# A change to a kernel

A Trainium2 kernel in Tile. Each change is traced through the code before it is run; then its result is given, and at the end why.

## The inputs

From the reference program:

~~~python
D_MODEL = 2048
BATCH = 1
SEQ = 256
DEPTH = 1
CHUNK = 64
CONV_WIDTH = 1024
CONV_K = 3
HG_HEADS = 8
HG_DK = 128
HG_DV = 128
HG_WIDTH = HG_HEADS * HG_DK
HG_CHUNK = 16
ATT_HEADS = 8
ATT_DH = 128
ATT_WIDTH = ATT_HEADS * ATT_DH
ATT_LEFT_CHUNKS = 8
BAND = ATT_LEFT_CHUNKS + 1
MAX_REL_DIST = 256
D_FF = 4 * D_MODEL
PLE_DIM = 256
N_BRANCH = 3
EPS = 1e-6
LB_FLOOR = 1e-30
MASK_VALUE = -1e30
IN_COLS = 3 * CONV_WIDTH + 4 * HG_WIDTH + 3 * ATT_WIDTH + N_BRANCH * D_MODEL
kernel_name = "hybrid_gated_conv_hgrn2_chunkattn_encoder"
_drawn_inputs = setup_inputs
def setup_inputs(seed: int = 0) -> dict:
    key = jax.random.key(seed)
    ks = jax.random.split(key, 20)
    f32 = jnp.float32
    def nrm(k, shape, scale):
        return jax.random.normal(k, shape, f32) * scale
    return {
        "x": nrm(ks[0], (BATCH, SEQ, D_MODEL), 1.0),
        "p": nrm(ks[1], (DEPTH, BATCH, SEQ, PLE_DIM), 1.0),
        "w_in": nrm(ks[2], (DEPTH, D_MODEL, IN_COLS), D_MODEL ** -0.5),
        "conv_w": nrm(ks[3], (DEPTH, CONV_K, CONV_WIDTH), CONV_K ** -0.5),
        "hg_lb_logits": nrm(ks[4], (DEPTH, HG_WIDTH), 0.5),
        "hg_norm_g": 1.0 + nrm(ks[5], (DEPTH, HG_DV), 0.02),
        "att_rel_bias": nrm(ks[6], (DEPTH, ATT_HEADS, 2 * MAX_REL_DIST + 1), 0.2),
        "w_branch": nrm(ks[7], (DEPTH, N_BRANCH, CONV_WIDTH, D_MODEL), CONV_WIDTH ** -0.5),
        "w_o": nrm(ks[8], (DEPTH, D_MODEL, D_MODEL), D_MODEL ** -0.5),
        "w_ff1": nrm(ks[9], (DEPTH, D_MODEL, D_FF), D_MODEL ** -0.5),
        "w_ff2": nrm(ks[10], (DEPTH, D_FF, D_MODEL), D_FF ** -0.5),
        "w_ple_in": nrm(ks[11], (DEPTH, PLE_DIM, D_MODEL), PLE_DIM ** -0.5),
        "w_ple_gate": nrm(ks[12], (DEPTH, D_MODEL, D_MODEL), D_MODEL ** -0.5),
        "g_mix": 1.0 + nrm(ks[13], (DEPTH, D_MODEL), 0.02),
        "g_ff": 1.0 + nrm(ks[14], (DEPTH, D_MODEL), 0.02),
        "g_ple": 1.0 + nrm(ks[15], (DEPTH, D_MODEL), 0.02),
        "g_final": 1.0 + nrm(ks[16], (D_MODEL,), 0.02),
    }
def setup_inputs(seed=0):
    import zlib
    import numpy as np
    out = dict(_drawn_inputs(seed))
    spreads = {}
    factors = {'hg_norm_g': 8.0, 'att_rel_bias': 4.234, 'g_ff': 3.489, 'g_ple': 8.0, 'g_final': 2.904}
    for name, (base, spread) in spreads.items():
        noise = np.random.default_rng([zlib.crc32(name.encode()), seed]).standard_normal(out[name].shape)
        drawn = base * np.exp(spread * noise) if base else spread * noise
        out[name] = __import__('jax').numpy.asarray(drawn.astype(out[name].dtype))
    for name, factor in factors.items():
        out[name] = (out[name] * factor).astype(out[name].dtype)
    return out
~~~

## The kernel

This version passes the check below. Parts that the changes do not touch are left out, as marked.

~~~python
from contextlib import ExitStack
import concourse.bass as bass
import concourse.tile as tile
from concourse import mybir
from concourse._compat import with_exitstack
F32 = mybir.dt.float32
F32R = mybir.dt.float32r
U32 = mybir.dt.uint32
AF = mybir.ActivationFunctionType
ALU = mybir.AluOpType
AX = mybir.AxisListType
P = 128
T = 256
D = 2048
NK = D // P
CW = 1024
DFF = 8192
PLE = 256
EPS = 1e-6
LB_FLOOR = 1e-30
MASK = -1e30
MAX_REL = 256
GH = 4
NFG = 4
FT = DFF // P // NFG
# ... lines 26 to 32 stand in the diff
    def tile_a(name, row, col, n):
        return [("a", name, row + 1024 * j, col) for j in range(n)]
# ... lines 35 to 42 stand in the diff
        for h in range(4 * g, 4 * g + 4):
            for c in (C_HQ, C_HF, C_HG):
                out += tile_a("w_in", 0, c + P * h, 2)
        for h in range(4 * g, 4 * g + 4):
            for c in (C_AQ, C_AK):
                out += tile_a("w_in", 0, c + P * h, 2)
        out += tile_b("w_in", C_AV + 512 * g)
# ... lines 50 to 79 stand in the diff
    wp = ctx.enter_context(tc.tile_pool(name="wp", bufs=5))
    big = ctx.enter_context(tc.tile_pool(name="big", bufs=1))
    ev = ctx.enter_context(tc.tile_pool(name="ev", bufs=3))
    acc = ctx.enter_context(tc.tile_pool(name="acc", bufs=4, space=bass.MemoryType.PSUM))
# ... lines 84 to 90 stand in the diff
    for _ in range(WARM):
        PE.matmul(wz[:, 0:P], zeros, zeros, start=True, stop=True)
# ... lines 93 to 105 stand in the diff
                if r == 0:
                    for k in range(4):
                        a, b = divmod(k, 2)
                        w = slice(512 * b, 512 * b + 512)
                        nc.sync.dma_start(self.raw[:, a, w], wst[0, :, 512 * k:512 * k + 512])
                        if k == 0:
                            nc.sync.dma_start(gn, gains)
                        load_x(k, 1)
                elif r < 4:
                    for j in range(2):
                        load_x(4 * r + 2 * j, 2)
                        nc.sync.dma_start(self.raw[:, j, :], wst[r, :, 1024 * j:1024 * j + 1024])
                else:
                    nc.sync.dma_start(self.raw, wst[r].rearrange("p (a b) -> p a b", a=2))
            self.n += 1
# ... lines 121 to 127 stand in the diff
                if r < 4:
                    k = 4 * r + 2 * half + j
                    split(XN[:, k, :], xr[:, k, :], g_mix[:, k:k + 1])
                S.activation(hi[:, w], raw[:, w], AF.Copy)
                tt(lo[:, w], raw[:, w], hi[:, w].bitcast(F32), ALU.subtract)
            return hi, lo
    XN = big.tile([P, NK, 512], F32R, name="XN", tag="b32")
    def load_x(k, n):
        nc.sync.dma_start(xr[:, k:k + n, :], xT[:, k:k + n, :])
    def split(dst, src, gain=None):
        if gain is None:
            S.activation(dst[:, 0:T], src, AF.Copy)
            tt(dst[:, T:2 * T], src, dst[:, 0:T].bitcast(F32), ALU.subtract)
        else:
            S.activation(dst[:, 0:T], src, AF.Copy, scale=gain)
            V.scalar_tensor_tensor(dst[:, T:2 * T], src, gain, dst[:, 0:T].bitcast(F32),
                                   op0=ALU.mult, op1=ALU.subtract)
    stream = Stream()
    nxt = stream.unit
    def mm_a(ps, unit, x, k0, nk=8, first=False, last=False, w0=0):
        hi, lo = unit
        for j in range(nk):
            w = slice(w0 + P * j, w0 + P * j + P)
            k = k0 + j
            PE.matmul(ps, hi[:, w], x[:, k, :], start=first and j == 0, stop=False,
                      skip_group_check=True)
            PE.matmul(ps[:, 0:T], lo[:, w], x[:, k, 0:T], start=False, stop=last and j == nk - 1,
                      skip_group_check=True)
    def joined(ps):
        t = ev.tile([P, T], F32, name="t")
        S.activation(t, ps[:, T:2 * T], AF.Copy)
        s = ev.tile([P, T], F32, name="s")
        tt(s, ps[:, 0:T], t, ALU.add)
        return s
    def prod_a(x, n=2):
        ps = acc.tile([P, 512], F32, name="ps")
        for j in range(n):
            mm_a(ps, nxt(), x, 8 * j, first=j == 0, last=j == n - 1)
            if j < n - 1:
                step()
        return joined(ps)
    def prods(x, n, mid=None):
        p0 = acc.tile([P, 512], F32, name="ps")
        p1 = acc.tile([P, 512], F32, name="ps")
        for j in range(2):
            mm_a(p0, nxt(), x, 8 * j, first=j == 0, last=j == 1)
            mm_a(p1, nxt(), x, 8 * j, first=j == 0, last=j == 1)
        if mid:
            mid()
        yield 0, joined(p0)
        yield 1, joined(p1)
        for i in range(2, n):
            yield i, prod_a(x)
    side = []
    def step():
# ... lines 183 to 208 stand in the diff
    masks = {H: cst.tile([P, 3, 32 // H], F32, name=f"mask{H}") for H in (2, 8, 32)}
    epst = cst.tile([P, 1], F32, name="epst")
    G.memset(ones_d, 1.0 / D)
    G.memset(epst, EPS)
    G.memset(ident, 1.0)
    G.affine_select(out=ident, in_=ident, compare_op=ALU.is_equal, fill=0.0, base=0,
                    pattern=[[-1, P]], channel_multiplier=1)
    def block_mask(m, step, lo, n):
        count = m.shape[1]
        G.memset(m, 1.0)
        G.affine_select(out=m, in_=m, compare_op=ALU.is_ge, fill=0.0, base=-lo,
                        pattern=[[-step, count]], channel_multiplier=1)
        G.affine_select(out=m, in_=m, compare_op=ALU.is_ge, fill=0.0, base=lo + n - 1,
                        pattern=[[step, count]], channel_multiplier=-1)
    block_mask(mask1, 2, 0, 1)
    for H, m in masks.items():
        for j in range(3):
            block_mask(m[:, j, :], 4 * H, j * H, H)
    rstd = cst.tile([P, T], F32, name="rstd")
    rcol = cst.tile([P, 2], F32, name="rcol")
    def norm1():
        for _ in range(NORM_AT):
            yield
        a = p1.tile([P, 4, T], F32, name="sq4", tag="aq")
        S.activation(a, xr[:, 0:4, :], AF.Square)
        for r in range(1, 4):
            yield
            b = p1.tile([P, 4, T], F32, name="sq4", tag=("ak", "av")[r % 2])
            S.activation(b, xr[:, 4 * r:4 * r + 4, :], AF.Square)
            tt(a, a, b, ALU.add)
        tt(a[:, 0:2], a[:, 0:2], a[:, 2:4], ALU.add)
        tt(a[:, 0], a[:, 0], a[:, 1], ALU.add)
        S.activation(rstd, mean_square(a[:, 0]), AF.Sqrt, bias=epst)
        V.reciprocal(rstd, rstd)
        yield
        pc = bgp.tile([P, 512], F32, name="bg")
        for t in range(2):
            PE.matmul(pc[:, t:t + 1], rstd[:, P * t:P * t + P], ones_d[:, 0:1], start=True, stop=True)
        S.activation(rcol, pc[:, 0:2], AF.Copy, scale=float(D // P))
    def mean_square(ss):
        pr = bgp.tile([P, 512], F32, name="bg")
        PE.matmul(pr[:, 0:T], ones_d, ss, start=True, stop=True)
        return pr[:, 0:T]
    yhg = big.tile([P, 8, 512], F32R, name="yhg", tag="b16", bufs=2)
    yat = big.tile([P, 8, 512], F32R, name="yat", tag="b16", bufs=2)
    p1 = tc.alloc_tile_pool(name="p1", bufs=1, reuse_waits="tile")
    def scaled(dst):
        tt(dst, prod_a(XN), rstd, ALU.mult)
        step()
    cw = cst.tile([P, 3, 8], F32, name="cw")
    lbl = cst.tile([P, 8], F32, name="lbl")
    ng = cst.tile([P, 1], F32, name="ng")
    lb = cst.tile([P, 8], F32, name="lb")
    le = cst.tile([P, 8], F32, name="le")
    lr = cst.tile([P, 8], F32, name="lr")
    lbf = cst.tile([P, 8], F32, name="lbf")
    oml = cst.tile([P, 8], F32, name="oml")
    def small_inputs():
        nc.sync.dma_start(cw, convw)
        nc.sync.dma_start(lbl, lblog)
        nc.sync.dma_start(ng, normg)
        tt(lb, lbl, lbl, ALU.subtract)
        S.activation(le, lb, AF.Exp)
        V.reciprocal(lr, le)
        tt(le, le, lr, ALU.mult)
        tt(lb, le, le, ALU.subtract)
        V.tensor_scalar(lbf, lb, LB_FLOOR, None, op0=ALU.max)
        V.tensor_scalar(oml, lb, -1.0, 1.0, op0=ALU.mult, op1=ALU.add)
    def hgrn(g, W, q, f, k, sg, v):
        n8 = 2 * GH
        AT = p1.tile([P, n8, P], F32, name="AT")
        X = p1.tile([P, GH, P], F32, name="X")
        G.memset(AT, 0.0)
        qa, ka, fa = (a.rearrange("p h t -> p (h t)") for a in (q, k, f))
        Wt = W.rearrange("p (h t) c -> p h t c", t=2)
        def scores(t):
            pl = bgp.tile([P, GH, T], F32, name="pl", bufs=1)
            for h in range(GH):
                PE.matmul(pl[:, h, 0:192], k[:, h, P * t:P * t + P], W[:, 2 * h + t, :],
                          start=True, stop=True)
            return pl, AT[:, GH * t:GH * t + GH, :]
        q2, k2, f2 = (a.rearrange("p (n two) -> p n two", two=2) for a in (qa, ka, fa))
        tt(q.rearrange("p h (t c) -> p h t c", t=2), Wt[:, :, :, 0:P],
           f.rearrange("p h (t c) -> p h t c", t=2), ALU.mult)
        S.activation(W[:, :, P:192], q2[:, :, 1].rearrange("p (c n) -> p c n", n=64), AF.Copy)
        yield
        yield
        id_b = ident.bitcast(U32)[:, None, :].to_broadcast([P, GH, P])
        m_b = mask1.bitcast(U32)[:, None, :].to_broadcast([P, GH, 64])
        for t in range(2):
            pl, at = scores(t)
            V.copy_predicated(at, id_b, pl[:, :, 0:P])
            V.copy_predicated(at.rearrange("p h (n two) -> p h n two", two=2)[:, :, :, 1], m_b,
                              pl[:, :, P:192])
            if t == 0:
                yield
        tt(q2[:, :, 1], q2[:, :, 1], f2[:, :, 0], ALU.mult)
        tt(k2[:, :, 0], k2[:, :, 0], f2[:, :, 1], ALU.mult)
        tot = p1.tile([P, GH * T // 2], F32, name="tot2")
        tt(tot, f2[:, :, 0], f2[:, :, 1], ALU.mult)
        for H in (2, 8, 32):
# ... lines 310 to 313 left out
            def over(a, m):
                return a.to_broadcast([P, a.shape[1], m, H])
            S.activation(W6[:, :, 0:2, :], q4[:, :, 1:3, :], AF.Copy)
            S.activation(W6[:, :, 3, :], q4[:, :, 3, :], AF.Copy)
            tt(W6[:, :, 2::3, :], q4[:, :, 2:4, :], over(t4[:, :, 1:3, None], 2), ALU.mult)
            tt(W6[:, :, 4, :], W6[:, :, 5, :], t4[:, :, 1:2].to_broadcast([P, n, H]), ALU.mult)
            if H < 32:
                u = p1.tile([P, n, 2], F32, name=f"u{H}")
                nt = p1.tile([P, n], F32, name=f"tot{4 * H}")
                tt(u[:, :, 1], t4[:, :, 2], t4[:, :, 3], ALU.mult)
                tt(u[:, :, 0], t4[:, :, 1], u[:, :, 1], ALU.mult)
                tt(nt, t4[:, :, 0], u[:, :, 0], ALU.mult)
            else:
                u = p1.tile([P, n, 2], F32, name=f"u{H}")
                tt(u[:, :, 1], t4[:, :, 2], t4[:, :, 3], ALU.mult)
                tt(u[:, :, 0], t4[:, :, 1], u[:, :, 1], ALU.mult)
            yield
            yield
            mk = masks[H].bitcast(U32)
            for t in range(2):
                pl, at = scores(t)
                a4 = at.rearrange("p h (b j i) -> p h b j i", j=4, i=H)
                p6 = pl[:, :, 0:192].rearrange("p h (b j i) -> p h b j i", j=6, i=H)
                for j, (tq, sk) in enumerate(((1, 0), (2, 1), (2, 0), (3, 2), (3, 0), (3, 1))):
                    m = mk[:, sk, None, :, None].to_broadcast([P, GH, nb, H])
                    V.copy_predicated(a4[:, :, :, tq, :], m, p6[:, :, :, j, :])
                if t == 0:
                    yield
            ks = slice(0, n, 2) if H == 32 else slice(0, n)
            qs = slice(1, n, 2) if H == 32 else slice(0, n)
            tt(q4[:, qs, 1:4, :], W6[:, qs, 0:5:2, :], over(t4[:, qs, 0:1, None], 3), ALU.mult)
            tt(k4[:, ks, 2, :], k4[:, ks, 2, :],
               t4[:, ks, 3:4].to_broadcast([P, k4[:, ks].shape[1], H]), ALU.mult)
            tt(k4[:, ks, 0:2, :], k4[:, ks, 0:2, :], over(u[:, ks, :, None], 2), ALU.mult)
            if H < 32:
                tot = nt
        yield
        pl = bgp.tile([P, GH, P], F32, name="bg")
        for h in range(GH):
            PE.matmul(pl[:, h, :], k[:, h, 0:P], q[:, h, P:T], start=True, stop=True)
        S.activation(X, pl, AF.Copy)
        yield
        yield
        os = p1.tile([P, 2, GH, P], F32, name="os", tag="W")
        ms = p1.tile([P, 2, GH], F32, name="ms")
        for t in range(2):
            po = bgp.tile([P, GH, P], F32, name="bg")
            for h in range(GH):
                v0, v1 = (v[:, u, P * h:P * h + P] for u in range(2))
                if t:
                    PE.matmul(po[:, h, :], X[:, h, :], v0, start=True, stop=False)
                    PE.matmul(po[:, h, :], AT[:, GH + h, :], v1, start=False, stop=True)
                else:
                    PE.matmul(po[:, h, :], AT[:, h, :], v0, start=True, stop=True)
            for h in range(GH):
                S.activation(os[:, t, h, :], po[:, h, :], AF.Square, accum_out=ms[:, t, h:h + 1])
            S.activation(ms[:, t, :], ms[:, t, :], AF.Sqrt, scale=1.0 / P, bias=epst)
            V.reciprocal(ms[:, t, :], ms[:, t, :])
            for h in range(GH):
                S.activation(os[:, t, h, :], po[:, h, :], AF.Copy, scale=ms[:, t, h:h + 1])
            yield
        for t in range(2):
            c = slice(P * t, P * t + P)
            pt = bgp.tile([P, GH, P], F32, name="bg")
            for h in range(GH):
                PE.transpose(pt[:, h, :], os[:, t, h, :], ident)
            y = k[:, :, c]
            V.scalar_tensor_tensor(y, pt, ng, sg[:, :, c], op0=ALU.mult, op1=ALU.mult)
            hi = yhg[:, GH * g:GH * g + GH, c]
            S.activation(hi, y, AF.Copy)
            tt(yhg[:, GH * g:GH * g + GH, T + P * t:T + P * t + P], y, hi.bitcast(F32),
               ALU.subtract)
            yield
    def attention(h, q, k, sT):
        yield
        scale = P ** -0.5
        bias = p1.tile([P, T], F32, name="bias", bufs=2)
        nc.sync.dma_start(bias, relb[h])
        G.memset(bias[0:64, 192:256], MASK)
        ps = bgp.tile([P, 512], F32, name="bg")
        PE.matmul(ps[:, 0:P], q[:, 0:P], k[:, 0:P], start=True, stop=True)
        PE.matmul(ps[:, P:384], q[:, P:T], k, start=True, stop=True)
        s = p1.tile([P, 384], F32, name="s_at", bufs=2)
        V.scalar_tensor_tensor(s[:, 0:P], ps[:, 0:P], scale, bias[:, P:T], op0=ALU.mult,
                               op1=ALU.add)
        V.scalar_tensor_tensor(s[:, P:384], ps[:, P:384], scale, bias, op0=ALU.mult,
                               op1=ALU.add)
        st = p1.tile([P, 8], F32, name="st", bufs=2)
        for i, (a, b) in enumerate(((0, P), (P, 384))):
            V.tensor_reduce(st[:, i:i + 1], s[:, a:b], axis=AX.X, op=ALU.max, negate=True)
            S.activation(s[:, a:b], s[:, a:b], AF.Exp, bias=st[:, i:i + 1],
                         accum_out=st[:, 2 + i:3 + i])
        V.reciprocal(st[:, 4:6], st[:, 2:4])
        for i, (a, b) in enumerate(((0, P), (P, 384))):
            S.activation(s[:, a:b], s[:, a:b], AF.Copy, scale=st[:, 4 + i:5 + i])
        yield
        yield
        yield
        pt = bgp.tile([P, 512], F32, name="bg")
        for i in range(3):
            PE.transpose(pt[:, P * i:P * i + P], s[:, P * i:P * i + P], ident)
        S.activation(sT, pt[:, 0:384], AF.Copy)
    side.append(norm1())
    for g in range(2):
        hv = p1.tile([P, 2, 512], F32, name="hv")
        hq = p1.tile([P, GH, T], F32, name="hq")
        hw = p1.tile([P, 2 * GH, 192], F32, name="W")
        hf = p1.tile([P, GH, T], F32, name="hf")
        hk = p1.tile([P, GH, T], F32, name="hk")
        hs = p1.tile([P, GH, T], F32, name="hs")
        prod_b(XN, hv)
        if g == 0:
            small_inputs()
        for j in range(GH):
            h = GH * g + j
            tt(hw[:, 2 * j:2 * j + 2, 0:P], prod_a(XN).rearrange("p (t c) -> p t c", t=2),
               rstd.rearrange("p (t c) -> p t c", t=2), ALU.mult)
            step()
            z = ev.tile([P, T], F32, name="z")
            scaled(z)
            S.activation(hf[:, j, :], z, AF.Sigmoid)
            V.tensor_scalar(hf[:, j, :], hf[:, j, :], oml[:, h:h + 1], lbf[:, h:h + 1],
                            op0=ALU.mult, op1=ALU.add)
            S.activation(hk[:, j, :], z, AF.Sigmoid, scale=-1.0)
            V.tensor_scalar(hk[:, j, :], hk[:, j, :], oml[:, h:h + 1], None, op0=ALU.mult)
            z = ev.tile([P, T], F32, name="z")
            scaled(z)
            S.activation(hs[:, j, :], z, AF.Sigmoid)
            tt(hs[:, j, :], hs[:, j, :], z, ALU.mult)
        side.append(hgrn(g, hw, hq, hf, hk, hs, hv))
        av = p1.tile([P, 2, 512], F32, name="av")
        aq = p1.tile([P, GH, T], F32, name="aq")
        ak = p1.tile([P, GH, T], F32, name="ak")
        aw = p1.tile([P, GH, 384], F32, name="aw")
        for j in range(GH):
            scaled(aq[:, j, :])
            scaled(ak[:, j, :])
            side.append(attention(GH * g + j, aq[:, j, :], ak[:, j, :], aw[:, j, :]))
        prod_b(XN, av)
        while side:
            step()
        for j in range(GH):
            po = bgp.tile([P, 512], F32, name="bg")
            v0, v1 = (av[:, t, P * j:P * j + P] for t in range(2))
            PE.matmul(po[:, 0:T], v0, aw[:, j, 0:T], start=True, stop=False,
                      skip_group_check=True)
            PE.matmul(po[:, P:T], v1, aw[:, j, T:384], start=False, stop=True,
                      skip_group_check=True)
            split(yat[:, GH * g + j, :], po[:, 0:T])
    p1.release()
    p2 = tc.alloc_tile_pool(name="p2", bufs=1, reuse_waits="tile")
    ycv = p2.tile([P, 8, 512], F32R, name="ycv")
    for i in range(8):
        u = p2.tile([P, T + 2], F32, name="u", bufs=2)
        y = p2.tile([P, T], F32, name="y", bufs=2)
        cc = p2.tile([P, T], F32, name="cc", bufs=2)
        G.memset(u[:, 0:2], 0.0)
        scaled(cc)
        scaled(u[:, 2:T + 2])
        tt(u[:, 2:T + 2], u[:, 2:T + 2], cc, ALU.mult)
        V.tensor_scalar(y, u[:, 2:T + 2], cw[:, 2, i:i + 1], None, op0=ALU.mult)
        V.scalar_tensor_tensor(y, u[:, 1:T + 1], cw[:, 1, i:i + 1], y, op0=ALU.mult, op1=ALU.add)
        V.scalar_tensor_tensor(y, u[:, 0:T], cw[:, 0, i:i + 1], y, op0=ALU.mult, op1=ALU.add)
        cb = p2.tile([P, T], F32, name="cb", bufs=2)
        scaled(cb)
# ... lines 479 to 649 stand in the diff
    from concourse.bass_utils import run_bass_kernel_spmd
    a = {k: np.asarray(v) for k, v in inputs.items()}
    w = {k: a[k].reshape(-1, a[k].shape[-1]) for k in
         ("w_in", "w_branch", "w_o", "w_ff1", "w_ff2", "w_ple_in", "w_ple_gate")}
    us = units()
    assert len(us) % 2 == 0
    wst = np.empty((len(us) // 2, P, 2, 1024), np.float32)
    for n, (kind, name, *at) in enumerate(us):
        m, dst = w[name], wst[n // 2, :, n % 2, :]
# ... lines 659 to 680 stand in the diff
        "relb": np.ascontiguousarray(a["att_rel_bias"][0][
            :, MAX_REL + P + np.arange(P)[:, None] - np.arange(T)[None, :]]),
# ... lines 683 to 691 stand in the diff
~~~

## The check

Each version is built for the chip and then run in the instruction-level simulator with its race detector on. The run must end, and the outputs must be finite and agree with the reference within bounds. A version can fail by a data race, a semaphore race, a deadlock, NaN or inf, wrong values, a read of memory that it has not written, or a refusal by the build. The simulator fills memory that was never written with NaN and refuses most reads of bytes that still belong to an earlier tile. Tile gives a tile its slot at its first write; tiles of one tag take their slots in the order in which the code first writes them, while other ready work may be reordered; a deadlock over slots is found when the kernel is built.

## Change 1, to the kernel above

~~~diff
--- before.py
+++ after.py
@@ -26,7 +26,8 @@
 PLE_AT = 1
 WARM = 8
 NORM_AT = 5
-LAST = 3
+NC = D // 512
+TURN_AT = 2
 C_CB, C_CC, C_CH, C_HQ, C_HF, C_HI, C_HG, C_AQ, C_AK, C_AV = [1024 * i for i in range(10)]
 C_GA, C_GB, C_GC = 10240, 12288, 14336
 def units():
@@ -35,8 +36,8 @@
     def pair_a(name, row, c0, c1):
         return [("a", name, row, c0), ("a", name, row, c1),
                 ("a", name, row + 1024, c0), ("a", name, row + 1024, c1)]
-    def tile_b(name, col):
-        return [("b", name, 256 * j, col) for j in range(8)]
+    def tile_b(name, col, row=0, n=8):
+        return [("b", name, row + 256 * j, col) for j in range(n)]
     out = []
     for g in range(2):
         out += tile_b("w_in", C_HI + 512 * g)
@@ -50,30 +51,26 @@
     for i in range(8):
         for c in (C_CC, C_CH, C_CB):
             out += tile_a("w_in", 0, c + P * i, 2)
-    for i in range(16):
+    for c in range(NC):
         for j in range(3):
-            out += tile_a("w_in", 0, (C_GA, C_GB, C_GC)[j] + P * i, 2)
-        for j in range(3):
-            out += tile_a("w_branch", j * CW, P * i, 1)
-    out += pair_a("w_o", 0, 0, P)
-    for i in range(2, 16):
-        out += tile_a("w_o", 0, P * i, 2)
+            out += tile_b("w_in", (C_GA, C_GB, C_GC)[j] + 512 * c)
+            out += tile_b("w_branch", 512 * c, j * CW, 4)
+    for c in range(NC):
+        out += tile_b("w_o", 512 * c)
     for f in range(NFG):
         out += pair_a("w_ff1", 0, f * 2048, f * 2048 + P)
         for i in range(2, FT):
             out += tile_a("w_ff1", 0, f * 2048 + P * i, 2)
-        out += pair_a("w_ff2", f * 2048, 0, P)
-        for i in range(2, 16):
-            out += tile_a("w_ff2", f * 2048, P * i, 2)
-            if f == PLE_AT and i % 4 == 2:
-                out.append(("p", "w_ple_in", 128 * (i - 2)))
-    out += pair_a("w_ple_gate", 0, 0, P)
-    for i in range(2, 16):
-        out += tile_a("w_ple_gate", 0, P * i, 2)
+        for c in range(NC):
+            out += tile_b("w_ff2", 512 * c, f * 2048)
+            if f == PLE_AT:
+                out += tile_b("w_ple_in", 512 * c, 0, 1)
+    for c in range(NC):
+        out += tile_b("w_ple_gate", 512 * c)
     return out
 @with_exitstack
-def encoder_kernel(ctx: ExitStack, tc: tile.TileContext, xT, pT, wst, gains, convw, lblog, normg,
-                   relb, out):
+def encoder_kernel(ctx: ExitStack, tc: tile.TileContext, xT, xtok, pT, wst, gains, gfin, convw, lblog,
+                   normg, relb, out):
     nc = tc.nc
     V, S, G, PE = nc.vector, nc.scalar, nc.gpsimd, nc.tensor
     cst = ctx.enter_context(tc.tile_pool(name="cst", bufs=1))
@@ -84,7 +81,7 @@
     bgp = ctx.enter_context(tc.tile_pool(name="bgp", bufs=2, space=bass.MemoryType.PSUM))
     def tt(out_, a, b, op):
         V.tensor_tensor(out_, a, b, op=op)
-    gn = cst.tile([P, 4, NK], F32, name="gn")
+    gn = cst.tile([P, 3, NK], F32, name="gn")
     zeros = cst.tile([P, P], F32, name="zeros")
     V.memset(zeros, 0.0)
     wz = bgp.tile([P, 512], F32, name="bg")
@@ -93,13 +90,13 @@
     warm = cst.tile([P, 2], F32, name="warm")
     V.memset(warm, 1.0)
     S.activation(warm[:, 0:1], warm[:, 1:2], AF.Copy)
-    g_mix, g_ff, g_ple, g_fin = (gn[:, j, :] for j in range(4))
+    g_mix, g_ff, g_ple = (gn[:, j, :] for j in range(3))
     xr = big.tile([P, NK, T], F32, name="xr", tag="b16", bufs=2)
     class Stream:
         def __init__(self):
             self.n = 0
             self.raw = None
-        def unit(self, hi=None):
+        def unit(self, hi=None, lo=None):
             r, half = divmod(self.n, 2)
             if half == 0:
                 self.raw = wp.tile([P, 2, 1024], F32, name="raw", bufs=3)
@@ -121,7 +118,8 @@
             raw = self.raw[:, half, :]
             if hi is None:
                 hi = wp.tile([P, 1024], F32R, name="hi")
-            lo = wp.tile([P, 1024], F32R, name="lo")
+            if lo is None:
+                lo = wp.tile([P, 1024], F32R, name="lo")
             m = 2 if r < 4 else 1
             for j in range(m):
                 w = slice(1024 // m * j, 1024 // m * (j + 1))
@@ -183,26 +181,42 @@
         for it in side[:]:
             if next(it, StopIteration) is StopIteration:
                 side.remove(it)
+    def mm_b(ps, unit, x, k0, t, first=False, last=False, sums=False):
+        hi, lo = unit
+        for j in range(2):
+            k = k0 + j
+            w = slice(512 * j, 512 * j + 512)
+            xh = x[:, k, P * t:P * t + P]
+            xl = x[:, k, T + P * t:T + P * t + P]
+            PE.matmul(ps, xh, hi[:, w], start=first and j == 0, stop=False)
+            PE.matmul(ps, xh, lo[:, w], start=False, stop=False)
+            PE.matmul(ps, xl, hi[:, w], start=False, stop=last and j == 1)
+    def prod_t(x, n=8):
+        ps = [acc.tile([P, 512], F32, name="ps") for _ in range(2)]
+        for u in range(n):
+            unit = nxt()
+            for t in range(2):
+                mm_b(ps[t], unit, x, 2 * u, t, first=u == 0, last=u == n - 1)
+            step()
+        return ps
     def prod_b(x, dst):
-        ps = [acc.tile([P, 512], F32, name="ps") for _ in range(2)]
-        for u in range(8):
-            hi, lo = nxt()
-            for j in range(2):
-                k = 2 * u + j
-                w = slice(512 * j, 512 * j + 512)
-                for t in range(2):
-                    xh = x[:, k, P * t:P * t + P]
-                    xl = x[:, k, T + P * t:T + P * t + P]
-                    PE.matmul(ps[t], xh, hi[:, w], start=k == 0, stop=False)
-                    PE.matmul(ps[t], xh, lo[:, w], start=False, stop=False)
-                    PE.matmul(ps[t], xl, hi[:, w], start=False, stop=k == NK - 1)
-            step()
+        ps = prod_t(x)
         def evacuate():
             yield
             yield
             for t in range(2):
                 S.activation(dst[:, t, :], ps[t], AF.Copy, scale=rcol[:, t:t + 1])
         side.append(evacuate())
+    def turn(src, c, put):
+        for _ in range(TURN_AT):
+            yield
+        for q in range(2):
+            pt = bgp.tile([P, 2, T], F32, name="bg")
+            for b in range(2):
+                for t in range(2):
+                    PE.transpose(pt[:, b, P * t:P * t + P],
+                                 src[t][:, P * (2 * q + b):P * (2 * q + b) + P], ident)
+            put(4 * c + 2 * q, pt)
     ident = cst.tile([P, P], F32, name="ident")
     ones_d = cst.tile([P, P], F32, name="ones_d")
     mask1 = cst.tile([P, 64], F32, name="mask1")
@@ -479,171 +493,136 @@
         tt(y, y, cb, ALU.mult)
         split(ycv[:, i, :], y)
     M = p2.tile([P, NK, 512], F32R, name="M")
-    for i in range(NK):
-        sg = []
-        for j in range(3):
-            z = p2.tile([P, T], F32, name=f"g{j}", tag=("cc", "cb", "y")[j], bufs=2)
-            scaled(z)
-            S.activation(z, z, AF.Sigmoid)
-            sg.append(z)
+    def put_m(k, pt):
+        hi = M[:, k:k + 2, 0:T]
+        S.activation(hi, pt, AF.Copy)
+        tt(M[:, k:k + 2, T:2 * T], pt, hi.bitcast(F32), ALU.subtract)
+    hh = None
+    for c in range(NC):
+        m = [p2.tile([P, 512], F32, name="m", bufs=4) for _ in range(2)]
         for j, y in enumerate((ycv, yhg, yat)):
-            tt(sg[j], prod_a(y, 1), sg[j], ALU.mult)
-            if j:
-                tt(sg[0], sg[0], sg[j], ALU.add)
-        split(M[:, i, :], sg[0])
-    hh = big.tile([P, NK, T], F32, name="hh", tag="b16", bufs=2)
-    for r in range(2):
-        nc.sync.dma_start(hh[:, 8 * r:8 * r + 8, :], xT[:, 8 * r:8 * r + 8, :])
+            ps = prod_t(XN)
+            sg = [p2.tile([P, 512], F32, name="sg", bufs=3) for _ in range(2)]
+            for t in range(2):
+                S.activation(sg[t], ps[t], AF.Sigmoid, scale=rcol[:, t:t + 1])
+            ps = prod_t(y, 4)
+            for t in range(2):
+                if j == 0:
+                    tt(m[t], ps[t], sg[t], ALU.mult)
+                else:
+                    tt(sg[t], ps[t], sg[t], ALU.mult)
+                    tt(m[t], m[t], sg[t], ALU.add)
+        side.append(turn(m, c, put_m))
+    hh = big.tile([P, 2, D], F32, name="hh", tag="b16", bufs=2)
+    for t in range(2):
+        nc.sync.dma_start(hh[:, t, :], xtok[:, t, :])
     XF = big.tile([P, NK, 512], F32R, name="XF", tag="b32")
-    def add_square(ss, src, first):
-        if first:
-            S.activation(ss, src, AF.Square)
-        else:
-            q = ev.tile([P, T], F32, name="sq")
-            S.activation(q, src, AF.Square)
-            tt(ss, ss, q, ALU.add)
-    ss = cst.tile([P, T], F32, name="ss")
-    for i, s in prods(M, NK):
-        tt(hh[:, i, :], hh[:, i, :], s, ALU.add)
-        split(XF[:, i, :], hh[:, i, :], g_ff[:, i:i + 1])
-        add_square(ss, hh[:, i, :], i == 0)
+    junk = cst.tile([P, 512], F32, name="junk")
+    def put_split(dst, gain):
+        def put(k, pt):
+            for b in range(2):
+                split(dst[:, k + b, :], pt[:, b, :], gain[:, k + b:k + b + 1])
+        return put
+    def chunk(c, t):
+        return hh[:, t, 512 * c:512 * c + 512]
+    def add_square(ss, c, t):
+        S.activation(junk, chunk(c, t), AF.Square, accum_out=ss[:, t, c:c + 1])
+    def mean_rows(dst, ss, t):
+        V.tensor_reduce(dst[:, t:t + 1], ss[:, t, :], axis=AX.X, op=ALU.add)
+        V.tensor_scalar(dst[:, t:t + 1], dst[:, t:t + 1], 1.0 / D, EPS, op0=ALU.mult, op1=ALU.add)
+    ss = cst.tile([P, 2, NC], F32, name="ss")
+    for c in range(NC):
+        ps = prod_t(M)
+        for t in range(2):
+            tt(chunk(c, t), ps[t], chunk(c, t), ALU.add)
+        side.append(turn([chunk(c, t) for t in range(2)], c, put_split(XF, g_ff)))
+        for t in range(2):
+            add_square(ss, c, t)
     p2.release()
-    r2 = cst.tile([P, T], F32, name="r2")
-    def norm2():
-        V.tensor_scalar(r2, mean_square(ss), EPS, None, op0=ALU.add)
-        V.reciprocal(r2, r2)
+    r2 = cst.tile([P, 2], F32, name="r2")
+    for t in range(2):
+        mean_rows(r2, ss, t)
+    V.reciprocal(r2, r2)
     p3 = tc.alloc_tile_pool(name="p3", bufs=1, reuse_waits="tile")
     A = p3.tile([P, FT, 512], F32R, name="A")
     pr = p3.tile([P, 2, T], F32, name="pr")
     nc.sync.dma_start(pr, pT)
+    gf = p3.tile([P, D], F32, name="gf")
+    nc.sync.dma_start(gf, gfin.to_broadcast([P, D]))
     PX = p3.tile([P, 2, 512], F32R, name="PX")
     for k in range(2):
         split(PX[:, k, :], pr[:, k, :])
-    pe = big.tile([P, NK, T], F32, name="pe", tag="b16", bufs=2)
-    def embed(c):
-        un = nxt()
-        for j in range(4):
-            if j < 2:
-                ps = bgp.tile([P, 512], F32, name="bg")
-            else:
-                if j == 2:
-                    p2 = bgp.tile([P, 2, 512], F32, name="pl", bufs=1)
-                ps = p2[:, j - 2, :]
-            mm_a(ps, un, PX, 0, nk=2, first=True, last=True, w0=T * j)
-            t = ev.tile([P, T], F32, name="t")
-            S.activation(t, ps[:, T:2 * T], AF.Copy)
-            tt(pe[:, 4 * c + j, :], ps[:, 0:T], t, ALU.add)
+    pe = big.tile([P, 2, D], F32, name="pe", tag="b16", bufs=2)
+    XG = None
     for f in range(NFG):
-        for i, s in prods(XF, FT, None if f else norm2):
+        for i, s in prods(XF, FT):
             u = ev.tile([P, T], F32, name="z")
             V.scalar_tensor_tensor(u, s, 0.0, s, op0=ALU.max, op1=ALU.mult)
             split(A[:, i, :], u)
-        for i, s in prods(A, NK):
-            tt(s, s, r2, ALU.mult)
-            tt(hh[:, i, :], hh[:, i, :], s, ALU.add)
+        if f == NFG - 1:
+            XG = big.tile([P, NK, 512], F32R, name="XG", tag="b32")
+        for c in range(NC):
+            ps = prod_t(A)
+            for t in range(2):
+                V.scalar_tensor_tensor(chunk(c, t), ps[t], r2[:, t:t + 1], chunk(c, t),
+                                       op0=ALU.mult, op1=ALU.add)
             if f == NFG - 1:
-                if i == 0:
-                    XG = big.tile([P, NK, 512], F32R, name="XG", tag="b32")
-                split(XG[:, i, :], hh[:, i, :], g_ple[:, i:i + 1])
-                add_square(ss, hh[:, i, :], i == 0)
-            if f == PLE_AT and i % 4 == 2:
-                embed(i // 4)
-    def norm3():
-        S.activation(rstd, mean_square(ss), AF.Sqrt, bias=epst)
-        V.reciprocal(rstd, rstd)
-    HG = p3.tile([P, NK, T], F32, name="HG")
-    ss2 = cst.tile([P, T], F32, name="ss2")
-    def gated(i, s, h=slice(0, T)):
-        S.activation(s, s, AF.Sigmoid)
-        tt(s, s, pe[:, i, h], ALU.mult)
-        tt(hh[:, i, h], hh[:, i, h], s, ALU.add)
-    for i, s in prods(XG, NK - LAST, norm3):
-        tt(s, s, rstd, ALU.mult)
-        gated(i, s)
-        add_square(ss2, hh[:, i, :], i == 0)
-        S.activation(HG[:, i, :], hh[:, i, :], AF.Copy, scale=g_fin[:, i:i + 1])
-    his = p3.tile([P, 2 * LAST, 1024], F32R, name="his", tag="A")
-    pss = [acc.tile([P, 512], F32, name="ps") for _ in range(LAST)]
-    halves = [slice(0, P), slice(P, T)]
-    XG2 = XG.rearrange("p k (two t) -> p k two t", two=2)
-    for m in range(LAST):
-        for u in range(2):
-            hi, lo = nxt(his[:, 2 * m + u, :])
-            for j in range(8):
-                k = 8 * u + j
-                PE.matmul(pss[m][:, 0:T], lo[:, P * j:P * j + P], XG[:, k, 0:T], start=k == 0,
-                          stop=False, skip_group_check=True)
-    rms = cst.tile([P, 2], F32, name="rms")
-    rc = cst.tile([P, 2], F32, name="rc")
-    sqs = {}
-    rfs = []
-    def main_part(n, m):
-        h = halves[n]
-        dst = pss[m].rearrange("p (two t) -> p two t", two=2)[:, :, h]
-        for k in range(NK):
-            u, j = divmod(k, 8)
-            PE.matmul(dst, his[:, 2 * m + u, P * j:P * j + P], XG2[:, k, :, h], start=False,
-                      stop=k == NK - 1, skip_group_check=True)
-    def finish(n, m):
-        i, h = NK - LAST + m, halves[n]
-        t = ev.tile([P, P], F32, name="t")
-        s = ev.tile([P, P], F32, name="s")
-        S.activation(t, pss[m][:, T + P * n:T + P * n + P], AF.Copy)
-        tt(s, pss[m][:, h], t, ALU.add)
-        tt(s, s, rstd[:, h], ALU.mult)
-        gated(i, s, h)
-        q = sqs[n, m] = ev.tile([P, P], F32, name="sq")
-        if m < LAST - 1:
-            S.activation(q, hh[:, i, h], AF.Square)
-        else:
-            tt(q, hh[:, i, h], hh[:, i, h], ALU.mult)
-            S.activation(warm[:, 0:1], s[:, 0:1], AF.Sqrt, scale=0.0)
-    def sums(n, ms):
-        if 0 in ms:
-            rfs.append(bgp.tile([P, 512], F32, name="bg"))
-            PE.matmul(rfs[n][:, P:P + 1], ss2[:, halves[n]], ones_d[:, 0:1], start=True, stop=False)
-        for m in ms:
-            PE.matmul(rfs[n][:, P:P + 1], sqs[n, m], ones_d[:, 0:1], start=False,
-                      stop=m == LAST - 1)
-    def factor(n):
-        S.activation(rms[:, n:n + 1], rfs[n][:, P:P + 1], AF.Sqrt, bias=epst)
-        if n == 0:
-            S.activation(warm[:, 0:1], rms[:, 0:1], AF.Sigmoid, scale=0.0)
-        V.reciprocal(rc[:, n:n + 1], rms[:, n:n + 1])
-        dg = ev.tile([P, P], F32, name="z")
-        V.tensor_scalar(dg, ident, rc[:, n:n + 1], float(D), op0=ALU.mult, op1=ALU.mult)
-        PE.matmul(rfs[n][:, 0:P], ones_d, dg, start=True, stop=True)
-    def write(n, parts):
-        h, i = halves[n], 0
-        for c, w in parts:
-            i0 = i
-            for _ in range(c):
-                if i < NK - LAST:
-                    o = HG[:, i:i + w, h]
-                    tt(o, o, rfs[n][:, None, 0:P].to_broadcast([P, w, P]), ALU.mult)
-                else:
-                    V.scalar_tensor_tensor(HG[:, i, h], hh[:, i, h], g_fin[:, i:i + 1],
-                                           rfs[n][:, 0:P], op0=ALU.mult, op1=ALU.mult)
-                i += w
-            nc.sync.dma_start(out[:, i0:i, h], HG[:, i0:i, h])
-    for m in range(LAST):
-        main_part(0, m)
-        finish(0, m)
-    sums(0, range(LAST - 1))
-    main_part(1, 0)
-    sums(0, [LAST - 1])
-    finish(1, 0)
-    main_part(1, 1)
-    factor(0)
-    finish(1, 1)
-    for m in range(2, LAST):
-        main_part(1, m)
-        finish(1, m)
-    sums(1, range(LAST))
-    factor(1)
-    write(0, ((8, 1), (4, 1), (4, 1)))
-    write(1, ((1, 3), (1, 5), (1, 5), (3, 1)))
+                side.append(turn([chunk(c, t) for t in range(2)], c, put_split(XG, g_ple)))
+                for t in range(2):
+                    add_square(ss, c, t)
+            if f == PLE_AT:
+                ps = prod_t(PX, 1)
+                for t in range(2):
+                    S.activation(pe[:, t, 512 * c:512 * c + 512], ps[t], AF.Copy)
+    r3 = cst.tile([P, 2], F32, name="r3")
+    ss2 = cst.tile([P, 2, NC], F32, name="ss2")
+    rf = cst.tile([P, 2], F32, name="rf")
+    def inverse_rms(dst, ss, t):
+        mean_rows(dst, ss, t)
+        S.activation(dst[:, t:t + 1], dst[:, t:t + 1], AF.Sqrt)
+        V.reciprocal(dst[:, t:t + 1], dst[:, t:t + 1])
+    def gated(c, t, ps):
+        sg = ev.tile([P, 512], F32, name="sg", bufs=2)
+        S.activation(sg, ps, AF.Sigmoid, scale=r3[:, t:t + 1])
+        tt(sg, sg, pe[:, t, 512 * c:512 * c + 512], ALU.mult)
+        tt(chunk(c, t), chunk(c, t), sg, ALU.add)
+        add_square(ss2, c, t)
+    def write(t):
+        c = NC - 1
+        V.scalar_tensor_tensor(chunk(c, t), chunk(c, t), rf[:, t:t + 1], gf[:, 512 * c:D],
+                               op0=ALU.mult, op1=ALU.mult)
+        nc.sync.dma_start(out[:, t, 512 * c:D], chunk(c, t))
+        for i in range(c):
+            if i % 2:
+                V.tensor_scalar(chunk(i, t), chunk(i, t), rf[:, t:t + 1], None, op0=ALU.mult)
+            else:
+                S.activation(chunk(i, t), chunk(i, t), AF.Copy, scale=rf[:, t:t + 1])
+            nc.sync.dma_start(out[:, t, 512 * i:512 * i + 512], chunk(i, t))
+    for t in range(2):
+        inverse_rms(r3, ss, t)
+    for c in range(NC - 1):
+        ps = prod_t(XG)
+        for t in range(2):
+            gated(c, t, ps[t])
+            tt(chunk(c, t), chunk(c, t), gf[:, 512 * c:512 * c + 512], ALU.mult)
     p3.release()
+    p4 = tc.alloc_tile_pool(name="p4", bufs=1, reuse_waits="tile")
+    his = p4.tile([P, 8, 1024], F32R, name="his")
+    los = p4.tile([P, 8, 1024], F32R, name="los")
+    ps = [acc.tile([P, 512], F32, name="ps") for _ in range(2)]
+    us = []
+    for u in range(8):
+        us.append(nxt(his[:, u, :], los[:, u, :]))
+        mm_b(ps[0], us[u], XG, 2 * u, 0, first=u == 0, last=u == 7)
+    gated(NC - 1, 0, ps[0])
+    for u in range(8):
+        mm_b(ps[1], us[u], XG, 2 * u, 1, first=u == 0, last=u == 7)
+    inverse_rms(rf, ss2, 0)
+    write(0)
+    gated(NC - 1, 1, ps[1])
+    inverse_rms(rf, ss2, 1)
+    write(1)
+    p4.release()
 def kernel(**inputs):
     import numpy as np
     import concourse.bacc as bacc
@@ -659,22 +638,23 @@
         if kind == "a":
             r, c = at
             dst.reshape(P, 8, P)[:] = m[r:r + 1024, c:c + P].reshape(8, P, P).transpose(1, 0, 2)
-        elif kind == "b":
+        else:
             r, c = at
             dst.reshape(P, 2, 512)[:] = m[r:r + 256, c:c + 512].reshape(2, P, 512).transpose(1, 0, 2)
-        else:
-            (c,) = at
-            dst.reshape(P, 4, 2, P)[:] = m[:, c:c + 512].reshape(2, P, 4, P).transpose(1, 2, 0, 3)
     def feature_major(m, n):
         return np.ascontiguousarray(m.reshape(T, n, P).transpose(2, 1, 0))
+    def token_major(m):
+        return np.ascontiguousarray(m.reshape(2, P, -1).transpose(1, 0, 2))
     def per_partition(v, n):
         return v.reshape(n, P).T
     arrays = {
         "xT": feature_major(a["x"][0], NK),
+        "xtok": token_major(a["x"][0]),
         "pT": feature_major(a["p"][0, 0], 2),
         "wst": wst.reshape(-1, P, 2048),
         "gains": np.ascontiguousarray(np.stack(
-            [per_partition(a[k].reshape(-1), NK) for k in ("g_mix", "g_ff", "g_ple", "g_final")], 1)),
+            [per_partition(a[k].reshape(-1), NK) for k in ("g_mix", "g_ff", "g_ple")], 1)),
+        "gfin": a["g_final"].reshape(1, D),
         "convw": np.ascontiguousarray(np.stack([per_partition(a["conv_w"][0, j], 8) for j in range(3)], 1)),
         "lblog": np.ascontiguousarray(per_partition(a["hg_lb_logits"][0], 8)),
         "normg": np.ascontiguousarray(a["hg_norm_g"][0].reshape(P, 1)),
@@ -683,9 +663,9 @@
     }
     nc = bacc.Bacc("TRN2", target_bir_lowering=False, num_devices=1)
     args = [nc.dram_tensor(k, v.shape, F32, kind="ExternalInput").ap() for k, v in arrays.items()]
-    out = nc.dram_tensor("out", (P, NK, T), F32, kind="ExternalOutput").ap()
+    out = nc.dram_tensor("out", (P, 2, D), F32, kind="ExternalOutput").ap()
     with tile.TileContext(nc) as tc:
         encoder_kernel(tc, *args, out)
     r = run_bass_kernel_spmd(nc, [arrays], core_ids=[0])
     o = r.results[0]["out"]
-    return np.ascontiguousarray(o.transpose(2, 1, 0)).reshape(1, T, D)
+    return np.ascontiguousarray(o.transpose(1, 0, 2)).reshape(1, T, D)
~~~

### Trace

1. Hunks in order.
- Constants: `LAST` goes; `NC = 4` and `TURN_AT = 2` arrive.
- `units()`: gate, branch, `w_o`, `w_ff2`, `w_ple_in` and `w_ple_gate` units become kind "b".
- Signature gains `xtok` and `gfin`; `gn` shrinks to 3 rows.
- `unit` accepts `lo`.
- `mm_b`, `prod_t` and `turn` are new; `turn` uses tag `bg`.
- Mix phase: p2 tags `m` (bufs 4) and `sg` (bufs 3); `M` is filled through `side`.
- `hh` and `pe` become [P,2,D], tag `b16`; `XF` is filled through `side`; `junk`, `ss`, `r2` are in `cst`.
- FF phase: `gf` in p3; `XG` is filled through `side`.
- Tail: p4 with `his` and `los`; ev tag `sg` (bufs 2).
- Host: packing, `xtok`, `gfin`, output layout.

2. Do the units match their consumption? For one mix chunk: 3 × (8 gate + 4 branch) = 36, and the loop takes `prod_t(XN)` then `prod_t(y, 4)` for each j, the same order. `w_o`: 8 per chunk. Each f: 32 `w_ff1` units, with the first four in `pair_a` order as `prods` takes them, then 8 `w_ff2` per chunk, plus one `w_ple_in` at f = 1. The gate takes 3 × 8 through `prod_t`, then 8 through `nxt(his, los)`. The counts agree, and all new groups have even totals (144, 32, 256 + 4, 32).

3. PSUM space: `acc` has 4 banks, `bg` 2, and `pl` 4096 B = 2, for 8 in total. `turn`'s `pt` is 2 × 256 × 4 = 2048 B, exactly one bank. `prod_t` holds two `ps` tiles, so two pairs fit in four slots. Each group in `mm_b` starts only at u = 0, j = 0, and every group has its own bank. The four transposes of `turn` write separate columns and do not accumulate. No fault here.

4. Operand legality. `V.scalar_tensor_tensor(chunk, ps[t], r2, chunk)` has one PSUM tensor, one SBUF tensor and an SBUF pointer scalar. The Trainium skill's PSUM page allows VectorE one tensor input from PSUM. `put_m` subtracts an SBUF tensor from a PSUM one, again a single PSUM input. `junk` is written and never read. `turn` transposes F32 into F32 PSUM. These hold.

5. Is `M` written before its reads? The turn for c = 3 is appended after the last `prod_t(y, 4)`. `prod_t(M)` calls `step()` after each unit: the first two calls meet the two yields, and the third, after u = 2, writes k = 12..15. Unit 6 is the first to read k = 12. The order in the code is right. `XG` is alike: its c = 3 turn runs after u = 2 of the first `prod_t(XG)`.

6. Is `XF` written before its reads? Its consumer is `prods`, not `prod_t`. For c = 3 of `prod_t(M)`, the turn is appended after all eight steps. What follows is `add_square`, `p2.release()`, `mean_rows`, the p3 tiles, then `prods(XF, FT)`.

Its first loop is `mm_a(p0, nxt(), x, 8 * j, ...)`, `mm_a(p1, ...)` for j = 0, 1, with no `step()`; `mid` is None. At j = 1 it reads k = 8..15. `XF[:, 12:16, :]` is written only by the c = 3 turn, which needs three steps. The first comes inside `prod_a` at i = 2, the second at i = 3, the third at i = 4. So the products for i = 0..3 read `XF[:, 12:16]` before anything writes it under that name. The `b32` slot held `XN`, so those bytes still belong to an earlier tile. This is a certain fault if the build completes.

7. SBUF room. Growth is large and every printed pool is known, so the total per partition during p2 can be formed in bytes.
- `wp`: raw 3 × 8192 = 24576; hi 5 × 4096 = 20480; lo 20480. Sum 65536.
- `big`: b32 16 × 512 × 4 = 32768; b16 2 × 16384 = 32768. Sum 65536.
- `ev`: t, s, z at 3 × 1024 each = 9216; new `sg` 2 × 2048 = 4096. Sum 13312.
- `p2`: ycv 16384; M 32768; u 2 × 1032; y, cc, cb 2 × 1024 each = 6144; m 4 × 2048 = 8192; sg 3 × 2048 = 6144. Sum 71696.

Without `cst` this is 65536 + 65536 + 13312 + 71696 = 216080. The Trainium skill's SBUF page gives 224 KiB active less 16 KiB of descriptor scratch, about 208 KiB = 212992. The sum is already 3088 over.

8. Within 5 KiB the rest has to be added. `cst`: gn 192, zeros 512, ident 512, ones_d 512, mask1 256, rstd 1024, junk 2048, and the three masks, `cw`, `lb` and its kin under 1 KiB. That makes about 5.5 KiB, so the total is near 221700, over by about 8.5 KiB.

Could anything overlap? `wp`, `big`, `ev` and `cst` are entered for the whole kernel; p1 is released before p2, and p3 comes after. `ycv`, `yhg`, `yat`, `XN` and `M` are all live in the mix loop. The tags `m` and `sg` replace no p2 tag, because u, y, cc and cb stay.

9. Does the same arithmetic accept the passing version? Its p2 is 57360, `ev` is 12288 (with `sq`), `cst` is about 7 KiB: 65536 + 65536 + 12288 + 57360 + ~7000 = about 207700, below 212992. So the limit and the sum are consistent with the kernel that builds. For p4, `his` and `los` take 65536: 65536 × 3 + 13312 + ~5500 = about 215400, also over the limit.

10. Remaining places. `m` with 4 slots: chunk c + 2 reuses chunk c's pair, whose turn ended in chunk c + 1. `sg` with three slots frees each slot after its multiply for j = 0, and after the add that follows it for j = 1 and 2. `hh` takes the slot of `yhg` and `pe` that of `yat`, both last read in the mix loop. `r3` reads `ss` after its last `add_square`. `write(0)` touches only t = 0 rows. The host transposes agree with [P,2,D]. None of these fails.

11. Weighing. Two faults stand. The pools of the p2 phase, and again of the p4 phase, need more than the usable 208 KiB, which the build meets before any instruction runs. The read of `XF[:, 12:16]` ahead of its turn would be refused in the simulator on every schedule. Should the allocator have more room than the stated 208 KiB, that read still stands as a fault. The forecast is a refusal by the build for lack of space, with the unwritten read as the second candidate.

Verdict before the run: the build refuses it (chance of passing: 3 in 100).

### Result

The version was refused by the build.

~~~text
ValueError: Not enough space for pool "p2" with 70.0625 kb per partition, max_allocated=0 in MemoryType.SB. There was 61.0625 kb per partition left
  Pool allocated at kernel.py:478
  line 668, in kernel: encoder_kernel(tc, *args, out)
~~~

## Trying a fix

Steps 7 to 9 found this: "p2" asks 70.0625 KiB, 61.0625 is left, a 9 KiB gap; p4's 64 KiB misses too. The patch also closes step 6's `XF` read, and the read of `gf` in `write` after `p3.release()`, which step 10 passed over.

~~~diff
--- before.py
+++ after.py
@@ -500,8 +500,8 @@
     hh = None
     for c in range(NC):
-        m = [p2.tile([P, 512], F32, name="m", bufs=4) for _ in range(2)]
+        m = [p2.tile([P, 512], F32, name="m", tag=("y", "cb")[t], bufs=2) for t in range(2)]
         for j, y in enumerate((ycv, yhg, yat)):
             ps = prod_t(XN)
-            sg = [p2.tile([P, 512], F32, name="sg", bufs=3) for _ in range(2)]
+            sg = [p2.tile([P, 512], F32, name="sg", tag="cc", bufs=2) for _ in range(2)]
             for t in range(2):
                 S.activation(sg[t], ps[t], AF.Sigmoid, scale=rcol[:, t:t + 1])
@@ -554,4 +554,6 @@
         split(PX[:, k, :], pr[:, k, :])
     pe = big.tile([P, 2, D], F32, name="pe", tag="b16", bufs=2)
+    while side:
+        step()
     XG = None
     for f in range(NFG):
@@ -583,5 +585,5 @@
         V.reciprocal(dst[:, t:t + 1], dst[:, t:t + 1])
     def gated(c, t, ps):
-        sg = ev.tile([P, 512], F32, name="sg", bufs=2)
+        sg = p3.tile([P, 512], F32, name="sg", bufs=2)
         S.activation(sg, ps, AF.Sigmoid, scale=r3[:, t:t + 1])
         tt(sg, sg, pe[:, t, 512 * c:512 * c + 512], ALU.mult)
@@ -606,12 +608,9 @@
             gated(c, t, ps[t])
             tt(chunk(c, t), chunk(c, t), gf[:, 512 * c:512 * c + 512], ALU.mult)
-    p3.release()
-    p4 = tc.alloc_tile_pool(name="p4", bufs=1, reuse_waits="tile")
-    his = p4.tile([P, 8, 1024], F32R, name="his")
-    los = p4.tile([P, 8, 1024], F32R, name="los")
+    his = p3.tile([P, 8, 1024], F32R, name="his", tag="A")
     ps = [acc.tile([P, 512], F32, name="ps") for _ in range(2)]
     us = []
     for u in range(8):
-        us.append(nxt(his[:, u, :], los[:, u, :]))
+        us.append(nxt(his[:, u, :], his[:, 4 + u, :]) if u < 4 else nxt())
         mm_b(ps[0], us[u], XG, 2 * u, 0, first=u == 0, last=u == 7)
     gated(NC - 1, 0, ps[0])
@@ -623,5 +622,5 @@
     inverse_rms(rf, ss2, 1)
     write(1)
-    p4.release()
+    p3.release()
 def kernel(**inputs):
     import numpy as np
~~~

Sharing tags `y`, `cb` and `cc` brings p2 to 62.0625 KiB, and moving `sg` from `ev` to p3 leaves 65.0625. p3 needs 50 KiB, with `his` in A's slot; the last four units take four of the five `hi` and `lo` slots. Draining `side` writes `XF` first, and `gf` stays alive. The risks are a slot deadlock from two `sg` slots or a fault the refusal hid; both look small. Chance of passing: 83 in 100.

The patched version passed the check.

The run confirms that the pools now fit and that no check objects; it was not run on a chip. The patch cures the space fault for the check. The drain before `XG = None` and the kept `gf` came in the same run, so neither is proven alone. Given up is the third `sg` slot of the mix loop. The last `XF` turn now stands ahead of the first `prods(XF, FT)` products in the code.

## Why change 1 failed

Pools open at the same time must fit together in one partition, each tag costing its slots times its largest tile, padded. The message applies this rule, and the SBUF page's roughly 208 KiB usable agrees with it. In the kernel before the change `m` and `sg` were absent, and `p2` took 57408 bytes, less than was left.

On a chip. The build refuses this version, so no program exists and nothing reaches a chip.

The trace in hindsight. Steps 7 and 8 decided it. Step 7's 71696 leaves `u` unpadded: at 1056 bytes a slot the pool is 71744, and step 8's "over by about 8.5 KiB" is 9 KiB. Step 9's 57360 is 57408 for the same reason.

Step 10 is false where it says "None of these fails". `write` reads `gf`, a `p3` tile, after `p3.release()` and with `p4` allocated. The patched version releases `p3` only at the end. This fault was never run alone.

Step 9's finding on `p4` holds: 65536 bytes exceed the 62528 left. The patched version has no `p4`; four units go to `his` in the slot of `A` and four to `wp`.

Step 6's early read of `XF[:, 12:16, :]` follows from the code: `prods` takes no `step()` before i = 2. The refusal came before that read could run, so the first result settles only the space question.

To carry over. When a change adds or enlarges tiles in a pool, or gives them more buffers, total that pool, padded, against what the other pools open at that time leave, and repeat this for every pool that is open together with it. Also check that no tile is read after its pool's release.
